# A change to a kernel

A Trainium2 kernel in raw Bass. Each change is traced through the code before it is run; then its result is given, and at the end why.

## The inputs

From the reference program:

~~~python
D_MODEL = 1024
BATCH = 1
SEQ = 256
DEPTH = 2
HEAD_DIM = 64
N_SB_HEADS = 12
SB_WIDTH = N_SB_HEADS * HEAD_DIM
N_MEM_HEADS = 4
MEM_WIDTH = N_MEM_HEADS * HEAD_DIM
MEM_TOKENS = 256
MIX_WIDTH = SB_WIDTH + MEM_WIDTH
POOL_WINDOWS = (2, 4, 8, 16)
N_POOL_GROUPS = len(POOL_WINDOWS)
POOL_WIDTH = SB_WIDTH
POOL_GROUP = POOL_WIDTH // N_POOL_GROUPS
D_FF = -(-8 * D_MODEL // (3 * 256)) * 256
SB_BLOCK = 128
N_A_LAYERS = DEPTH // 2
N_B_LAYERS = DEPTH - N_A_LAYERS
EPS = 1e-6
DEPTH_2 = 1
N_HEADS_A = 8
N_IDX_HEADS = 8
IDX_DIM = 32
TOPK_TOKENS = 256
N_HEADS_B = 8
N_KV_GROUPS_B = 2
HEADS_PER_GROUP = N_HEADS_B // N_KV_GROUPS_B
CMP_BLOCK = 32
CMP_STRIDE = 16
CMP_HIDDEN = 128
SLC_BLOCK = 64
N_SLC_BLOCKS = 16
WINDOW = 512
FORCED_SCORE = 1.0e4
N_BUCKETS = 32
MAX_DISTANCE = 128
D_FF_2 = 4 * D_MODEL
Q_BLOCK_A = 128
Q_BLOCK_B = 64
W_QA = N_HEADS_A * HEAD_DIM
W_KA = HEAD_DIM
W_VA = HEAD_DIM
W_QI = N_IDX_HEADS * IDX_DIM
W_KI = IDX_DIM
W_WI = N_IDX_HEADS
def setup_inputs(seed=0):
    out = dict(first_inputs(seed))
    for name, value in second_inputs(seed + 1).items():
        if name != "x":
            out[name + "_2"] = value
    return out
def setup_inputs(seed=0):
    import zlib
    import numpy as np
    out = dict(_drawn_inputs(seed))
    spreads = {}
    factors = {'mem_norm': 8.0,
     'kv_norm': 2.841,
     'b_norm_mix': 4.897,
     'norm_mix_2': 3.283,
     'cmp_pe_k_2': 8.0,
     'cmp_pe_v_2': 3.078,
     'norm_mlp_2': 3.141,
     'norm_final_2': 2.727}
    for name, (base, spread) in spreads.items():
        noise = np.random.default_rng([zlib.crc32(name.encode()), seed]).standard_normal(out[name].shape)
        drawn = base * np.exp(spread * noise) if base else spread * noise
        out[name] = __import__('jax').numpy.asarray(drawn.astype(out[name].dtype))
    for name, factor in factors.items():
        out[name] = (out[name] * factor).astype(out[name].dtype)
    return out
~~~

## The kernel

This version passes the check below. Parts that the changes do not touch are left out, as marked.

~~~python
import math
from contextlib import ExitStack
import numpy as np
import concourse.bass as bass
from concourse import mybir
S = 256
D = 1024
P = 128
KC = D // P
FF1 = 2816
FF2 = 4096
SB = 768
HD = 64
# ... lines 14 to 17 left out
NEG = -1.0e30
TAKEN = -3.0e38
TABLE_J0 = 255
PAD = 16
# ... lines 22 to 32 left out
U0, G0, EMPTIED_BY, PAIR = {}, {}, [], []
# ... lines 34 to 38 left out
    for _k in range(_g):
# ... lines 40 to 42 left out
for _n, _c, _g, _e in JOBS:
    for _k in range(_g):
        if _n in QUADS:
            PAIRS[G0[_n] + _k] = ((0, 1), (2, 3))[_k % 2]
        if _n in ("a_down", "b_down"):
            PAIR[G0[_n] + _k] = 2 + _k
            PAIRS[G0[_n] + _k] = (2 + _k,)
def emptied(g, engine):
    return EMPTIED_BY[:g + 1].count(engine)
GAMMAS = ["mem_norm", "a_norm_mix", "a_norm_ffn", "kv_norm", "b_norm_mix", "b_norm_ffn", "norm_mix_2",
          "norm_mlp_2", "final_norm"]
GCOL = {n: 8 * i for i, n in enumerate(GAMMAS)}
NGROW = 8 * len(GAMMAS) + SB // P
NORMS = ["a_mix", "mem", "a_ffn", "b_mix", "b_ffn", "final1", "mix2", "mlp2", "final2"]
NORM = {n: i for i, n in enumerate(NORMS)}
SET = {n: i for i, n in enumerate(["a_mix", "mem", "a_ffn", "b_mix", "b_ffn", "mix2", "branches", "mlp2"])}
HALF = {n: i for i, n in enumerate(["in", "a_out", "a_down", "q", "b_out", "b_down", "branch_a", "out2", "down2"])}
A0 = {"mem_a": 0, "mem_b": 4, "nsa": 8, "dsa": 24}
O0 = {"mem_a": 0, "sb": 2, "mem_b": 8, "nsa": 10, "dsa": 14}
def build(nc, A):
# ... lines 63 to 65 left out
    with ctx:
        def sem(name):
            return ctx.enter_context(nc.semaphore(name))
        first = (nc.sbuf_base + 511) // 512 * 512
        plan = {"at": 0}
        def place(name, cols, dt=fp32, at=None):
            if at is None:
                at = plan["at"]
                plan["at"] += cols
            return nc.alloc_sbuf_tensor_at(name, [P, cols], dt, offset=first + 4 * at)
# ... lines 76 to 81 left out
        m_hi = place("m_hi", KC * S, f32r)
        m_lo = place("m_lo", KC * S, f32r)
# ... lines 84 to 92 left out
        kvm = place("kvm", 2 * 2 * 512)
# ... lines 94 to 107 left out
        assert first + 4 * plan["at"] <= nc.sbuf_usable_end, (first + 4 * plan["at"], nc.sbuf_usable_end)
        cur = {"at": r1}
        def over(name, cols):
            t = place(name, cols, at=cur["at"])
            cur["at"] += cols
            assert cur["at"] <= r2, name
# ... lines 114 to 141 left out
        cur["at"] = r1
        strip = over("strip", 16 * 384)
        front = over("front", 2 * W_FRONT)
# ... lines 145 to 151 stand in the diff
        s_gact, s_gdve = sem("groups_emptied_act"), sem("groups_emptied_dve")
        s_x, s_mem, s_cst, s_pin, s_out = (sem(n) for n in ("x_loaded", "mem_loaded", "consts_loaded",
                                                                  "pool_loaded", "out_stored"))
# ... lines 155 to 162 left out
        s_blank, s_gw, s_rT0, s_rb0 = (sem(n) for n in ("window_blanks", "group_weights_split", "mixer_rms_turned",
                                                        "mixer_rms_rows"))
        s_ghi, s_glo = sem("grouped_hi"), sem("grouped_lo")
        s_qk, s_qkc = sem("qk_transposed"), sem("qk_copied")
        s_lg, s_m, s_e, s_p = sem("logits"), sem("row_max"), sem("exps"), sem("probs")
        s_pt, s_ptc, s_pv = sem("probs_transposed"), sem("probsT_copied"), sem("values_mixed")
        s_ohi, s_olo = sem("pair_hi"), sem("pair_lo")
        s_z, s_abs, s_sbe, s_sbl, s_tri, s_wt, s_sbpv = (sem(n) for n in ("sb_scores", "sb_negated", "sb_log1p",
            "sb_softplus", "sb_summed", "sb_weights", "sb_mixed"))
        s_neg, s_ptd = sem("sb_mask_rounded"), sem("probsT_copied_dve")
        s_rTq, s_rbq = sem("query_rms_turned"), sem("query_rms_rows")
        s_sg, s_hb, s_ht, s_hhi, s_hlo = (sem(n) for n in ("gate_act", "hidden", "hidden_transposed",
                                                         "hidden_hi", "hidden_lo"))
# ... lines 176 to 202 left out
        def ch(t, c, n=1):
            return t[:, c * S:(c + n) * S]
        def chT(t, c, T):
            return t[:, c * S + T * P:c * S + (T + 1) * P]
        def bank(b, lo=0, hi=512):
            return ps[:, b, lo:hi]
        def both(t, cols, lo, n=512):
            return t[:, 0:2 * cols].rearrange("p (t n) -> p t n", t=2)[:, :, lo:lo + n]
        def pair_banks(q, lo=0, hi=512):
            return ps[:, 2 * q:2 * q + 2, lo:hi]
        def quad_banks(k, lo=0, hi=512):
            return ps[:, 4 * k:4 * k + 4, lo:hi]
        def slot(t, k, lo=0, hi=1024):
# ... lines 216 to 225 left out
        rst = {n: tiny[:, 160 + 2 * i:162 + 2 * i] for i, n in enumerate(NORMS + ["front"])}
        rms_rows = kvm[:, 0:S]
# ... lines 228 to 243 left out
        per = cw[0:32, 578:706]
        stack = cw[0:60, 706:736]
        acc = pb[0:60, 0:512]
        def x2(n, z=None):
            v = m_hi[:, 966 * n:966 * n + 960].rearrange("p (j z c) -> p j z c", j=16, z=2)
# ... lines 249 to 254 left out
        dup = kvm[:, 0:2 * 768]
        def prob_of(p, e, lo, hi):
            return prob[:, 768 * (p % 2) + 384 * e + lo:768 * (p % 2) + 384 * e + hi]
# ... lines 258 to 261 left out
        def mem_probs(stage, h, lo=0, hi=512):
            return memP[stage][:, 512 * h + lo:512 * h + hi]
        def mem_probsT(h, lo=0, hi=512):
# ... lines 265 to 272 stand in the diff
        def _(sp):
            def x_half(nb):
# ... lines 275 to 321 left out
            for j in range(2):
                load(U0["front_a"] + j, 0, A["front"][j * P:(j + 1) * P, :])
# ... lines 324 to 333 left out
        def _(pool):
# ... lines 335 to 347 left out
            for g, w in enumerate(WINDOWS):
                for t in range(w - 1):
                    blank(early[:, PAD * g + t:PAD * g + t + 1], float(w) / (t + 1))
            assert blanks[0] == N_BLANK
            pool.wait_ge(s_pin, 16)
            for n, (rows, part, at) in enumerate(GROUP_PARTS):
# ... lines 354 to 363 left out
            nc.gpsimd.memset(stage[0:16, 0:512], NEG).then_inc(s_tab, 1)
            pool.wait_ge(s_tab, 1)
            pool.wait_ge(s_tin, 16)
            for n, (lo, hi) in enumerate(BUCKETS):
# ... lines 368 to 379 left out
            for n, kv in enumerate(("k", "v")):
                pool.dma_start(per[16 * n:16 * n + 16, :], A[f"cmp_pe_{kv}_2"].rearrange("(j r) d -> j (r d)", r=2))\
                    .then_inc(s_ind, 16)
                pool.dma_start(w2[:, HD * n:HD * n + HD], A[f"cmp_w2_{kv}_2"]).then_inc(s_ind, 16)
# ... lines 384 to 388 left out
            pool.wait_ge(s_gact, emptied(G0["front"] + 1, "act"))
            copied(X_KC, C_KC + HD, -HD, HD)
            copied(X_VC, C_VC + HD, -HD, HD)
            pool.wait_ge(s_gact, emptied(G0["front"] + 2, "act"))
            copied(X_KA, C_KA, 0, HD)
            copied(X_KI, C_KI, 0, 32)
            copied(X_KS, C_KS + HD, -HD, HD)
            pool.wait_ge(s_gact, emptied(G0["front_rest"], "act"))
            copied(X_KW, C_KW + HD, -HD, HD)
            pool.wait_ge(s_sel, 1)
            for h in range(8):
                if h == 6:
                    pool.wait_ge(s_m, A0["nsa"] + 16)
                for T, (lo, hi) in enumerate(CAUSAL):
# ... lines 403 to 410 left out
        def _(act):
# ... lines 412 to 418 left out
            def split_hi(us, i=0, n=UNIT):
# ... lines 420 to 422 left out
                A_(ring(w_hi, us)[:, 0:n], ring(raw, us)[:, 0:n], ACT.Copy).then_inc(s_hi, 1)
# ... lines 424 to 432 left out
            def transposed_hi(k, dsts, banks):
                for r in banks:
                    act.wait_ge(s_tp, 4 * k + r + 1)
                    for j in range(2):
                        for g, hi in dsts:
                            c = 2 * r + j
                            src = bank(4 + r, S * j, S * j + S)
                            if g is None:
                                ins = A_(ch(hi, c), src, ACT.Copy)
                            else:
                                ins = A_(ch(hi, c), src, ACT.Copy, scale=gam[:, g + c:g + c + 1])
                    ins.then_inc(s_nhi, 1)
            def enter_norm(norm, prev, set_, dsts, following, rows_first=False, squares_first=False):
# ... lines 446 to 451 left out
                act.wait_ge(s_gdve, emptied(G0[prev], "dve"))
# ... lines 453 to 456 left out
                act.wait_ge(s_gdve, emptied(G0[prev] + 1, "dve"))
# ... lines 458 to 466 left out
            def mem_copy(stage, p):
                act.wait_ge(s_pt, A0[stage] + 2 * p + 1)
                A_(mem_probsT(2 * p), bank(MEM_L[p]), ACT.Copy).then_inc(s_ptc, 1)
            def mem_hi(stage, p):
                pair_hi((O0[stage] + p, 6 + p), s_pv, A0[stage] + 2 * p + 2, a_hi if stage == "mem_a" else m_hi)
# ... lines 472 to 478 stand in the diff
            def presplit(name):
                for j in range(2):
# ... lines 481 to 484 left out
            def empty_group(g, view, norm, func=ACT.Copy, hi=512):
# ... lines 486 to 488 left out
                ins.then_inc(s_gact, 1)
            k_x, k_m = SET["a_mix"], SET["mem"]
            to_a, to_m = [(GCOL["a_norm_mix"], a_hi)], [(GCOL["mem_norm"], m_hi)]
            def part_hi(n, us=0):
# ... lines 493 to 497 left out
                A_(w_hi[:, v], raw[:, v], ACT.Copy).then_inc(s_hi if n == 3 else s_inh, 1)
# ... lines 499 to 516 left out
            A_(root_rows[:, :], bank(4, 0, S), ACT.Copy).then_inc(s_rb0, 1)
            split_hi(U0["mem_a"])
            act.wait_ge(s_idn, 2)
            A_(ident_r[:, :], ident[:, :], ACT.Copy).then_inc(s_idr, 1)
# ... lines 521 to 528 left out
            empty_group(G0["mem_a"], both(kvm[:, 0:1024], 512, 0), "mem")
            def grouped_hi(c):
                act.wait_ge(s_grp, c + 1)
                g = 8 * len(GAMMAS) + c
                A_(ch(a_hi, c), bank(c % 2, 0, S), ACT.Copy, scale=gam[:, g:g + 1]).then_inc(s_ghi, 1)
            def q_copy(k, dst, b, scale):
                act.wait_ge(s_qk, k)
                A_(dst, bank(b), ACT.Copy, scale=scale).then_inc(s_qkc, 1)
            q_copy(1, mkTA[:, :], 5, 1.0)
            split_hi(U0["a_out"])
            for n in range(2):
                act.wait_ge(s_pool, 4 * n + 4)
                A_(pool_hi[:, 3 * S * n:3 * S * n + 3 * S].rearrange("p (c n) -> p c n", n=S),
                   windows(win_u)[:, 3 * n:3 * n + 3, PAD:], ACT.Copy).then_inc(s_poolh, 1)
# ... lines 543 to 556 left out
            empty_group(G0["mem_b"], both(kvm[:, 1024:2048], 512, 0), "mem")
# ... lines 558 to 560 left out
            def rms_rows_copy(n):
                act.wait_ge(s_rT, n)
                A_(rms_rows, bank(4, 0, S), ACT.Copy).then_inc(s_rb, 1)
            def corrections(job, counted, bs, b_of):
                if not isinstance(b_of, int) or b_of >= 2:
                    act.wait_ge(s_gdve, emptied(G0[job] - 1, "dve") + b_of - 1)
                A_(slices(slot(mlp_b, bs % 2)), quad_banks(bs % 2, S, 2 * S), ACT.Copy).then_inc(s_cor, 1)
            def gated_act(name, done, norm):
                def body(bs, i, entry=False):
# ... lines 570 to 581 left out
                    A_(h_hi[:, bass.ds(512 * bs + 1024 * i, 512)], slot(mlp_a, bs % 2, 512, 1024), ACT.Copy).then_inc(s_hhi, 1)
# ... lines 583 to 620 left out
            A_(rms_rows, bank(4, 0, S), ACT.Copy).then_inc(s_rbq, 1)
# ... lines 622 to 624 left out
            A_(sb_neg_r[:, :].rearrange("p (z n) -> p z n", z=2), sb_neg, ACT.Copy).then_inc(s_neg, 1)
# ... lines 626 to 644 left out
            def sb_weights(p):
# ... lines 646 to 648 left out
                A_(sbW[:, 768 * (p % 2):768 * (p % 2) + 768].rearrange("p (z n) -> p z n", z=2),
                   ps[:, SB_BANK[p % 3]:SB_BANK[p % 3] + 2, 0:384], ACT.Exp).then_inc(s_wt, 1)
            def sb_hi(p):
                pair_hi((O0["sb"] + p, p), s_sbpv, p + 1)
# ... lines 653 to 691 left out
            def cmp_copy(n):
                act.wait_ge(s_mm, U0[("cmp_k", "cmp_v")[n]] + 1)
                A_(acc[:, 256 * n:256 * n + 256], ps[0:60, 7, 256 * n:256 * n + 256], ACT.Copy).then_inc(s_acc, 1)
            def x2_hi(n):
                act.wait_ge(s_x2p, n + 1)
                A_(x2(n, 0), x2_tokens(n), ACT.Copy).then_inc(s_x2h, 1)
# ... lines 698 to 703 left out
            A_(peT, bank(4, 0, 32), ACT.Copy).then_inc(s_pec, 1)
# ... lines 705 to 709 left out
            q_copy(6, ch(TT, 8, 2), 4, 1.0)
            q_copy(7, ch(TT, 10, 2), 5, 1.0)
            cmp_copy(0)
            split_hi(U0["front_a"])
# ... lines 714 to 719 left out
            split_hi(U0["front_a"] + 1)
            act.wait_ge(s_gact, emptied(G0["front_rest"], "act"))
# ... lines 722 to 730 left out
            q_copy(8, ch(TT, 4, 2), 6, HD ** -0.5)
            q_copy(9, ch(TT, 6, 2), 5, HD ** -0.5)
            act.wait_ge(s_cmpp, 1)
            A_(kcmpT, bank(7, 0, 30), ACT.Copy)
            A_(vcmp, bank(7, 128, 256), ACT.Copy).then_inc(s_cmpc, 1)
            split_hi(U0["gates"] + 1)
            q_copy(10, ch(TT, 12, 2), 4, 1.0)
            front_block("front_a", 0, U0["front_a"] + 2, 0)
            q_copy(11, ch(TT, 14, 2), 7, 1.0)
            act.wait_ge(s_clm, 1)
            A_(pc_v, pc_v, ACT.Exp).then_inc(s_cex, 1)
            split_hi(U0["gates"] + 2)
            def gate_block(b):
                act.wait_ge(s_mm, U0["gates"] + 2 * b + 2)
# ... lines 745 to 750 stand in the diff
                        act.wait_ge(s_pt, a0 + 2 * p - 3 + e)
                        A_(probT_of(p - 2, e), bank(TB + e, 0, 384), ACT.Copy).then_inc(s_ptc, 1)
                if p < n:
                    for e in range(2):
                        a = a0 + 2 * p + e
                        act.wait_ge(s_m, a + 1)
                        for T, (lo, hi) in enumerate(CAUSAL):
                            v = prob_of(p, e, lo, hi)
# ... lines 759 to 761 left out
                if p == 0:
                    q_copy(12, ch(TT, 0, 2), 6, HD ** -0.5)
                if p == 1:
                    q_copy(13, ch(TT, 2, 2), 7, HD ** -0.5)
                    act.wait_ge(s_cpt, 1)
# ... lines 767 to 774 stand in the diff
            for n in (1, 0):
                v = both(gates, 2 * D, D * n, D)
# ... lines 777 to 784 left out
            def up2(bs, i, qs=(0, 1)):
# ... lines 786 to 791 left out
                A_(h_hi[:, bass.ds(1024 * bs + 2048 * i, 1024)], slot(mlp_a, bs % 2), ACT.Copy).then_inc(s_hhi, 1)
# ... lines 793 to 801 left out
            def last_squares(T):
                for n, (lo, hi) in enumerate(LAST_COLUMNS[T]):
                    act.wait_ge(s_xadd, 2 * T + n + 1)
                    A_(tok(kvm, D, T)[:, lo:hi], tok(x_sb, D, T)[:, lo:hi], ACT.Square, scale=D ** -0.5,
# ... lines 806 to 809 left out
            def last_rows(T):
# ... lines 811 to 813 left out
                A_(v, v, ACT.Copy, scale=rst["final2"][:, T:T + 1]).then_inc(s_fin2, 1)
# ... lines 815 to 819 left out
        def _(dve):
# ... lines 821 to 836 left out
            def inverse_rms(name, tile=None):
                at = slice(0, 2) if tile is None else slice(tile, tile + 1)
# ... lines 839 to 851 left out
            def transposed_lo(k, dsts, banks):
                for r in banks:
                    dve.wait_ge(s_nhi, 4 * k + r + 1)
                    for j in range(2):
                        for g, hi, lo in dsts:
                            c = 2 * r + j
                            src, h = bank(4 + r, S * j, S * j + S), ch(hi, c).bitcast(fp32)
                            if g is None:
                                ins = V.tensor_tensor(ch(lo, c), src, h, ALU.subtract)
                            else:
                                ins = V.scalar_tensor_tensor(ch(lo, c), src, gam[:, g + c:g + c + 1], h,
# ... lines 863 to 880 left out
            def enter_norm(norm, prev, units, set_, dsts, following, sum_first=False):
# ... lines 882 to 895 left out
                if following in ("a_gu", "b_gu"):
                    inverse_rms(norm).then_inc(s_rst, 1)
# ... lines 898 to 907 stand in the diff
                ins.then_inc(s_dve, 1)
                return chain[0]
            def mem_max(stage, h):
                dve.wait_ge(s_lg, A0[stage] + h + 1)
# ... lines 912 to 923 left out
            def mem_lo(stage, p):
                pair_lo((O0[stage] + p, 6 + p), *((a_hi, a_lo) if stage == "mem_a" else (m_hi, m_lo)))
# ... lines 926 to 935 left out
            to_a, to_m = [(GCOL["a_norm_mix"], a_hi, a_lo)], [(GCOL["mem_norm"], m_hi, m_lo)]
# ... lines 937 to 967 left out
            V.scalar_tensor_tensor(qTA[:, :].rearrange("p (z n) -> p z n", z=2),
                                   bank(right + 1).rearrange("p (z n) -> p z n", z=2), HD ** -0.5, rows_over(2),
                                   ALU.mult, ALU.mult).then_inc(s_gdve, 1)
            split_lo(U0["mem_a"] + 1)
            dve.wait_ge(s_gdve, emptied(G0["in"] + 1, "dve"))
# ... lines 973 to 982 left out
            ends = early[:, :].rearrange("p (g n) -> p g n", n=PAD)
            for sums, rows, c0, g in ((SA, slice(0, P), 0, 0), (SA, slice(0, 64), 1, 0),
                                      (SB_, slice(64, P), 1, 1), (SB_, slice(0, P), 2, 1)):
                v = sums[rows, c0:c0 + 4:3, PAD:2 * PAD]
                marked(V.tensor_tensor(v, v, ends[rows, g:g + 3:2], ALU.mult))
# ... lines 988 to 1001 left out
            def grouped_lo(c):
                dve.wait_ge(s_ghi, c + 1)
                g = 8 * len(GAMMAS) + c
                V.scalar_tensor_tensor(ch(a_lo, c), bank(c % 2, 0, S), gam[:, g:g + 1], ch(a_hi, c).bitcast(fp32),
# ... lines 1006 to 1028 left out
            def gated_dve(name, done, norm):
                def body(bs, i, entry=False):
# ... lines 1031 to 1041 left out
                    dve.wait_ge(s_gdve, emptied(G0[name] - 1, "dve") + b_of + 1)
# ... lines 1043 to 1155 left out
            def x2_assemble(n):
                dve.wait_ge(s_x2t, n + 1)
                for par in range(2):
                    for g in range(2):
                        z = S * (g ^ par)
                        src = ps[64 * par:64 * par + 64, 5 + n, z + par:z + par + 1]
# ... lines 1162 to 1178 left out
            dve.wait_ge(s_gact, emptied(G0["front"] + 2, "act"))
            V.tensor_scalar(wi.rearrange("p (t n) -> p t n", t=2), both(front, W_FRONT, C_WI, 8), (8 * 32) ** -0.5, None,
                            ALU.mult).then_inc(s_wi, 1)
            split_lo(U0["front_a"])
            def index_sum(h):
                dve.wait_ge(s_rl, h + 1)
                dve.wait_ge(*((s_ac, h) if h else (s_wi, 1)))
                for T, (lo, hi) in enumerate(CAUSAL):
# ... lines 1187 to 1198 left out
            split_lo(U0["front_a"] + 1)
            dve.wait_ge(s_gbe, 1)
            link(V.tensor_scalar(gb, gb, -NEG, 1.0, ALU.min, ALU.add))
# ... lines 1202 to 1216 left out
            n, a0 = len(CAUSAL_PAIRS), A0["nsa"]
            replaced = 0
            def top_found():
                if replaced:
                    dve.wait_ge(s_dve, replaced)
                for T, (lo, hi) in enumerate(CAUSAL):
                    ins = V.max(top8[:, 8 * T:8 * T + 8], sc[:, lo:hi])
                return marked(ins)
            def top_taken(found):
                dve.wait_ge(s_dve, found)
                for T, (lo, hi) in enumerate(CAUSAL):
# ... lines 1228 to 1231 left out
            for T, (lo, hi) in enumerate(CAUSAL):
# ... lines 1233 to 1237 left out
            for T in range(2):
                for odd in range(2):
                    v = pc[:, 256 * T:256 * T + 256].rearrange("p (h z n) -> p h z n", h=4, z=2)[:, :, odd, 0:15]
                    at = (8 + odd) * 384 + 224 + 128 * T
                    b_ = strip[:, at:at + 1]
                    b_ = bass.AP(b_.tensor, b_.offset, [b_.ap[0], [768, 4], [-16, 15]])
                    src = bank(5 + odd, 60 * T, 60 * T + 60).rearrange("p (h n) -> p h n", h=4)
                    ins = V.tensor_tensor(v, src, b_, ALU.add)
# ... lines 1246 to 1253 left out
            for _k in range(TOPS_AHEAD):
# ... lines 1255 to 1258 left out
            link(V.reciprocal(crec, csum))
            dve.wait_ge(s_gb, 1)
            link(V.tensor_tensor(crec.rearrange("p (t n) -> p t n", t=2), crec.rearrange("p (t n) -> p t n", t=2),
# ... lines 1262 to 1267 stand in the diff
                        a = a0 + 2 * p + e
                        if p >= 2:
# ... lines 1270 to 1280 stand in the diff
                    found = top_found()
                    if k + 1 < TOP_STEPS[p]:
# ... lines 1283 to 1287 left out
                if p < n:
                    inverted = []
                    for e in range(2):
                        dve.wait_ge(s_e, a0 + 2 * p + e + 1)
                        inverted.append(marked(V.reciprocal(rrec[e], rsum[e])))
                    for e in range(2):
                        dve.wait_ge(s_dve, inverted[e])
                        for T, (lo, hi) in enumerate(CAUSAL):
                            v, r = prob_of(p, e, lo, hi), rrec[e][:, T:T + 1]
                            if u["gate"] is None:
                                ins = V.tensor_scalar(v, v, r, None, ALU.mult)
                            else:
# ... lines 1300 to 1307 stand in the diff
                    dve.wait_ge(s_dve, replaced)
                    V.tensor_scalar(sel[:, 0:384], sc[:, 0:384], TAKEN, NEG, ALU.not_equal, ALU.mult).then_inc(s_sel, 1)
# ... lines 1310 to 1319 left out
            for nb in range(2):
# ... lines 1321 to 1324 left out
                dve.wait_ge(s_gdve, emptied(G0["branch_a"] + nb, "dve"))
# ... lines 1326 to 1333 left out
            def up2(bs, i, qs=(0, 1)):
# ... lines 1335 to 1342 left out
                dve.wait_ge(s_gdve, emptied(G0["up2"] - 1, "dve") + b_of + 1)
# ... lines 1344 to 1403 left out
        def _(pe):
            MM = nc.tensor.matmul
# ... lines 1406 to 1408 left out
            def pair_free(g, q):
                before = [h for h in range(g) if q in PAIRS[h]]
                if before:
                    e = EMPTIED_BY[before[-1]]
                    pe.wait_ge(s_gact if e == "act" else s_gdve, emptied(before[-1], e))
# ... lines 1414 to 1528 left out
            def x_flips(prev, nb):
                def call():
                    pe.wait_ge(s_gdve, emptied(G0[prev] + nb, "dve"))
# ... lines 1532 to 1551 left out
            def in_slices(us, c, nb, parts, which, start=False, stop=False):
                for s in range(4):
                    b = 2 * PAIR[G0["in"] + nb] + s // 2
                    at = D * (c % 2) + 512 * nb + P * s
                    ins = MM(bank(b, S * (s % 2), S * (s % 2) + S), ring(parts, us)[:, at:at + P], ch(which, c),
# ... lines 1557 to 1610 left out
            def grouped(c):
# ... lines 1612 to 1619 left out
                for pn, (x, w) in enumerate(((pool_hi, g_hi), (pool_hi, g_lo), (pool_lo, g_hi))):
                    for i, (n, at) in enumerate(blocks):
                        k, col = 3 * (c // 3) + n, 7 * P * (c // 3) + at
                        ins = MM(bank(c % 2, 0, S), w[:, col:col + P], x[:, S * k:S * k + S],
# ... lines 1624 to 1630 left out
            def mem_keys(l):
                return lambda c, T: kvm[:, 1024 * l + 512 * T + P * c:1024 * l + 512 * T + P * c + P]
            def mem_logits(stage, p, qT, mkT):
                for T in range(2):
                    for e in range(2):
                        r = slice(64 * e, 64 * e + 64)
                        ins = MM(bank(MEM_L[p] + e, S * T, S * T + S), qT[r, S * p + P * T:S * p + P * T + P],
                                 mkT[r, S * p:S * p + S], start=True, stop=True)
                        if T:
                            ins.then_inc(s_lg, 1)
# ... lines 1641 to 1653 left out
            def mem_values(stage, l, p):
                o = O0[stage] + p
                if o >= 2:
                    pe.wait_ge(s_olo, o - 1)
                pe.wait_ge(s_ptc, A0[stage] // 2 + p + 1)
                pe.wait_ge(s_ptd, A0[stage] // 2 + p + 1)
# ... lines 1660 to 1666 stand in the diff
            memory_piece(0)
            pe.wait_ge(s_gact, emptied(G0["mem_a"], "act"))
            two_chunks(5, mem_keys(0))
# ... lines 1670 to 1690 left out
            def mixed_a(c):
                if c >= 6:
                    pe.wait_ge(s_olo, c - 5)
            wide_job("a_out", 4, AH, need=mixed_a, inside=x_flips("a_out", 0))
            both_parts = a_both[:, :].rearrange("p (z c n) -> p z c n", z=2, n=S)
            def wide_slices(us, c, k, which):
                for s in which:
                    at = 512 * (c % 4) + P * s
                    ins = MM(bank(4 * k + s).rearrange("p (z n) -> p z n", z=2), ring(w_hi, us)[:, at:at + P], both_parts[:, :, c, :],
                             start=c == 0, stop=False)
                return ins
            def narrow_slices(us, c, k, which):
                for s in which:
                    at = 512 * (c % 4) + P * s
                    ins = MM(bank(4 * k + s, 0, S), ring(w_lo, us)[:, at:at + P], ch(a_hi, c), start=False, stop=c == KC - 1)
# ... lines 1706 to 1715 left out
            def first_block(name, set_, prev, turned=None):
                need, us, g = normed(set_), U0[name], G0[name]
                left = PAIR[G0[prev]]
                halves = [(2 * q, 2 * q + 1) for q in (left, 1 - left)]
                pair_free(g, left)
# ... lines 1721 to 1730 left out
                pair_free(g, 1 - left)
# ... lines 1732 to 1745 left out
            def blocks_loop(name, bs, i):
# ... lines 1747 to 1749 left out
                else:
                    pe.wait_ge(s_gdve, emptied(G0[name] - 1, "dve") + b_of - 1)
# ... lines 1752 to 1774 left out
            def b_round(r):
                pe.wait_ge(s_gact, emptied(G0["kv"] + 1, "act"))
# ... lines 1777 to 1827 left out
            def sb_values(p):
                o = O0["sb"] + p
                pe.wait_ge(s_wt, p + 1)
                pe.wait_ge(s_olo, o - 1)
                outs = [ps[64 * e:64 * e + 64, OB + o % 2, 0:S] for e in range(2)]
                for e in range(2):
                    v0 = SB + HD * (2 * p + e)
                    MM(outs[e], tok(kvB, 2 * SB, 0)[:, v0:v0 + HD], sb_half(sbW, p, e, 0, 256), start=True, stop=False)
                for e in range(2):
                    v0 = SB + HD * (2 * p + e)
# ... lines 1838 to 1869 left out
            pe.wait_ge(s_gdve, emptied(G0["q"], "dve"))
# ... lines 1871 to 1876 left out
            def out_piece(c):
# ... lines 1878 to 1882 left out
                pe.wait_ge(s_olo, O0["sb"] + c + 1)
                out_columns(c // 2, 0, (c % 2,))
            for p in range(5):
                sb_sums(p)
                if p == 1:
                    pe.wait_ge(s_gdve, emptied(G0["q"] + 1, "dve"))
# ... lines 1889 to 1909 left out
            pe.wait_ge(s_olo, O0["mem_b"])
# ... lines 1911 to 1914 left out
            pe.wait_ge(s_olo, O0["nsa"])
# ... lines 1916 to 1926 left out
            def cmp_flips():
                pe.wait_ge(s_gact, emptied(G0["front"] + 1, "act"))
# ... lines 1929 to 1955 left out
            def index_products(four):
                if four:
                    pe.wait_ge(s_rl, 4)
                    pe.wait_ge(s_gact, emptied(G0["front_rest"], "act"))
                else:
                    pe.wait_ge(s_gact, emptied(G0["front"] + 2, "act"))
                for T, (lo, hi) in enumerate(CAUSAL):
                    for q in range(4):
                        r = slice(32 * q, 32 * q + 32)
                        c0 = S * (8 + four) + P * T
                        ins = MM(bank(INDEX_BANK[4 * four + q], lo, hi), TT[r, c0:c0 + P], TT[r, 11 * S:11 * S + hi - lo],
# ... lines 1967 to 1975 left out
            def index_inputs():
                pe.wait_ge(s_gact, emptied(G0["front"] + 2, "act"))
# ... lines 1978 to 1983 left out
            def cmp_kv():
                pe.wait_ge(s_gel, 1)
                for q in range(4):
                    MM(ps[32 * q:32 * q + 32, 7, 0:30], w2[:, 32 * (q % 2):32 * (q % 2) + 32], gel[:, 0:30],
                       start=True, stop=True)
                for g in range(2):
                    for q in range(4):
                        ins = MM(ps[32 * q:32 * q + 32, 7, P + HD * g:P + HD * g + HD], cw[:, 30 + 15 * g:62 + 15 * g],
                                 w2[:, HD:2 * HD], start=True, stop=True)
                ins.then_inc(s_cmpp, 1)
            def q_head(slot0, h, T):
                return TT[64 * (h % 2):64 * (h % 2) + 64, S * (slot0 + h // 2) + P * T:S * (slot0 + h // 2) + P * T + P]
            def cmp_logits():
                pe.wait_ge(s_cmpc, 1)
                pe.wait_ge(s_qkc, 9)
                for T in range(2):
                    for h in range(8):
                        c0 = 60 * T + 15 * (h // 2)
                        r = slice(64 * (h % 2), 64 * (h % 2) + 64)
                        ins = MM(bank(5 + h % 2, c0, c0 + 15), q_head(4, h, T),
# ... lines 2004 to 2013 left out
            def front_a_piece(n):
                us, g = U0["front_a"] + n // 4, G0["front_a"]
# ... lines 2016 to 2022 left out
            def gate_piece(n):
                u, k = n // 4, n % 4
                us, g = U0["gates"] + u, G0["gates"] + u // 2
                if n % 8 == 0:
                    group_free(g)
                if k == 0:
                    pe.wait_ge(s_lo, us + 1)
                ins = mult_pieces(us, [(4 * (u % 2) + k, 2 * PAIR[g], 512, 512 * k)], AH, 0, KC - 1)
                if k == 3:
                    ins.then_inc(s_mm, 1)
            for b in range(3):
                group_free(G0["front"] + b)
                for q in range(2):
                    block_unit(U0["front"] + 2 * b + q, 0, q, G0["front"] + b, AH,
                               before={(0, 0): {2: x_flips("b_down", 1)}, (2, 0): {2: cmp_flips, 3: cmp_flips_exchanged}}.get((b, q)),
# ... lines 2038 to 2063 left out
            front_a_piece(7)
            keys(7, C_KW, X_KW, 6)
            pe.wait_ge(s_idr, 1)
# ... lines 2067 to 2079 stand in the diff
                pe.wait_ge(s_ptc, a0 + 2 * p - 4)
                for e in range(2):
                    pe.wait_ge(s_p, a0 + 2 * p + e + 1)
                    for c in range(3):
                        ins = nc.tensor.transpose(bank(TB + e, P * c, P * c + P), prob_of(p, e, P * c, P * c + P),
                                                  ident[:, :])
                    ins.then_inc(s_pt, 1)
            def pair_values(p):
# ... lines 2088 to 2096 stand in the diff
                        q0 = 32 * (h % 4)
                        MM(outs[e], vcmp[q0:q0 + 15, HD * (h // 4):HD * (h // 4) + HD],
                           pct[q0:q0 + 15, S * (h // 4):S * (h // 4) + S], start=True, stop=False)
                for e in range(2):
                    MM(outs[e], v[0], probT_of(p, e)[:, 0:S], start=u["first"] and not u["cmp"], stop=False)
                for e in range(2):
                    MM(outs[e][:, P:S], v[1], probT_of(p, e)[:, S:S + P], start=False, stop=u["last"])\
                        .then_inc(s_pv, 1)
# ... lines 2105 to 2138 stand in the diff
            pe.wait_ge(s_olo, O0["dsa"] + 4)
            def mix_flips(nb):
                def call():
# ... lines 2142 to 2167 left out
    of = np.where(n < 16, n, np.minimum(large, 31))
# ... lines 2169 to 2174 left out
MEM_OUT = {0: 6, 1: 4, 8: 6, 9: 4}
CAUSAL = ((0, 128), (128, 384))
# ... lines 2177 to 2179 left out
def units_of(o0, chunk0, heads):
    out = []
    for h, branches in enumerate(heads):
        for n, b in enumerate(branches):
            end = h % 2 == 1 and n == len(branches) - 1
            out.append({"bias": None, "sel": False, "gate": None, "cmp": False, "head": h, "first": n == 0,
                        "last": n == len(branches) - 1, "pair": (o0 + h // 2, h % 2 == 0 and n == 0),
                        "end": (o0 + h // 2, chunk0 + h // 2) if end else None, **b})
    return out
CAUSAL_PAIRS = []
for _h in range(0, 8, 2):
    _out = O0["nsa"] + _h // 2
    CAUSAL_PAIRS += [
        {"head": _h, "bias": 8 + _h, "gate": 8 + _h, "sel": False, "cmp": True, "q": 4,
         "k": (12 + _h // 4, 13 - _h // 4),
         "v": C_VS + HD * (_h // 4), "out": _out, "first": True, "last": False, "end": None},
        {"head": _h, "bias": 8 + _h, "gate": 16 + _h, "sel": False, "cmp": False, "q": 4,
         "k": (14 + _h // 4, 15 - _h // 4),
         "v": C_VW + HD * (_h // 4), "out": _out, "first": False, "last": True, "end": (_out, 4 + _h // 2)}]
for _h in range(0, 8, 2):
# ... lines 2200 to 2212 stand in the diff
    i = np.arange(P)
    le = (i[:, None] < i[None, :]).astype(np.float32)
    one = np.ones((P, P), np.float32)
    tri = -(i[:, None] >= i[None, :]).astype(np.float32)
    neg = np.where(le > 0, 0.0, NEG).astype(np.float32)
# ... lines 2218 to 2220 left out
    for g, w in enumerate((2, 4, 8, 16)):
        m = ((t[None, :] - t[:, None] >= 0) & (t[None, :] - t[:, None] < w)) / np.minimum(t + 1, w)[None, :]
        pool[:, :, g, :] = (m - np.eye(S)).reshape(2, P, S)
    causal = np.where(t[None, :] <= t[:, None], 0.0, NEG).astype(np.float32)
# ... lines 2225 to 2277 left out
~~~

## The check

Each version is built for the chip and then run in the instruction-level simulator with its race detector on. The run must end, and the outputs must be finite and agree with the reference within bounds. A version can fail by a data race, a semaphore race, a deadlock, NaN or inf, wrong values, a read of memory that it has not written, or a refusal by the build. The simulator fills memory that was never written with NaN and refuses most reads of bytes that still belong to an earlier tile.

## Change 1, to the kernel above

~~~diff
--- before.py
+++ after.py
@@ -145,7 +145,7 @@
         TT = over("TT", 16 * S)
         prob = over("prob", 2 * 2 * 384)
         ps = ctx.enter_context(nc.psum_tensor("ps", [P, 8, 512], fp32))
-        L0, TB, OB = 4, 6, 2
+        TB, OB = 6, 2
         s_raw = [sem(f"raw_loaded{i}") for i in range(NRAW)]
         s_xl, s_inl, s_inh, s_ino = sem("x_left_loaded"), sem("first_half_loaded"), sem("first_parts_hi"), sem("first_parts_lo")
         s_hi, s_lo, s_mm = sem("hi_split"), sem("lo_split"), sem("unit_multiplied")
@@ -265,8 +265,13 @@
             return (pb, pt)[h // 2][:, 512 * (h % 2) + lo:512 * (h % 2) + hi]
         def sb_half(t, p, e, lo=0, hi=384):
             return t[:, 768 * (p % 2) + 384 * e + lo:768 * (p % 2) + 384 * e + hi]
-        def out_bank(o):
-            return MEM_OUT[o] if o in MEM_OUT else 2 + o % 2
+        def out_of(o):
+            if o >= O0["nsa"]:
+                return bank(OB, S * (o % 2), S * (o % 2) + S)
+            return bank(MEM_OUT[o] if o in MEM_OUT else OB + o % 2, 0, S)
+        def logits_of(p, e, T):
+            b, at = LOGITS_AT[p % 2][e][T]
+            return bank(b, at, at + P * (T + 1))
         block = ctx.enter_context(nc.Block())
         PASSES = ((0, 0), (0, 1), (1, 0))
         @block.sync
@@ -472,7 +477,7 @@
             def pair_hi(end, sem_, val, into=m_hi):
                 o, c = end
                 act.wait_ge(sem_, val)
-                A_(ch(into, c), bank(out_bank(o), 0, S), ACT.Copy).then_inc(s_ohi, 1)
+                A_(ch(into, c), out_of(o), ACT.Copy).then_inc(s_ohi, 1)
             act.wait_ge(s_gamT, 1)
             A_(gam[:, 0:NGROW], bank(0, 0, NGROW), ACT.Copy).then_inc(s_gam, 1)
             act.wait_ge(s_gam, 1)
@@ -745,6 +750,9 @@
                 empty_group(G0["gates"] + b, both(gates, 2 * D, 512 * b), "front")
             n, a0 = len(CAUSAL_PAIRS), A0["nsa"]
             for p in range(n + 3):
+                if p >= 4 and p % 2 == 0:
+                    for end in ends_of(p - 4):
+                        pair_hi(end, s_pv, a0 + 2 * p - 4)
                 if 2 <= p < n + 2:
                     act.wait_ge(s_pv, a0 + 2 * p - 6)
                     for e in range(2):
@@ -767,8 +775,6 @@
                     A_(pct[:, :], bank(6), ACT.Copy).then_inc(s_cptc, 1)
                 if p in GATE_EMPTY:
                     gate_block(GATE_EMPTY[p])
-                if p >= 3 and CAUSAL_PAIRS[p - 3]["end"] is not None:
-                    pair_hi(CAUSAL_PAIRS[p - 3]["end"], s_pv, a0 + 2 * p - 4)
                 if p in GATE_SPLIT:
                     split_hi(U0["gates"] + GATE_SPLIT[p])
             act.wait_ge(s_gact, emptied(G0["gates"] + 3, "act"))
@@ -898,10 +904,10 @@
                 split_lo(U0[following] + 2)
                 if following not in ("a_gu", "b_gu"):
                     inverse_rms(norm).then_inc(s_rst, 1)
-            def pair_lo(end, hi=m_hi, lo=m_lo):
+            def pair_lo(end, hi=m_hi, lo=m_lo, his=0):
                 o, c = end
-                dve.wait_ge(s_ohi, o + 1)
-                V.tensor_tensor(ch(lo, c), bank(out_bank(o), 0, S), ch(hi, c).bitcast(fp32),
+                dve.wait_ge(s_ohi, max(o + 1, his))
+                V.tensor_tensor(ch(lo, c), out_of(o), ch(hi, c).bitcast(fp32),
                                 ALU.subtract).then_inc(s_olo, 1)
             def marked(ins):
                 chain[0] += 1
@@ -1262,6 +1268,10 @@
                                  gb.rearrange("p (t n) -> p t n", t=2)[:, :, 0:8], ALU.mult))
             V.tensor_tensor(pc_v, pc_v, per_row(crec), ALU.mult).then_inc(s_cp, 1)
             for p in range(n + 3):
+                if p >= 4 and p % 2 == 0:
+                    ends = ends_of(p - 4)
+                    for end in ends:
+                        pair_lo(end, his=ends[-1][0] + 1)
                 if p < n:
                     u = CAUSAL_PAIRS[p]
                     for e in range(2):
@@ -1270,11 +1280,11 @@
                             dve.wait_ge(s_pt, a - 3)
                         if u["sel"]:
                             dve.wait_ge(s_selb, u["bias"] + e + 1)
-                        dve.wait_ge(s_lg, a + 1)
+                        dve.wait_ge(s_lg, a + 1 if p < 2 else a0 + 2 * (p | 1) + 2)
                         for T, (lo, hi) in enumerate(CAUSAL):
                             b0 = 384 * (u["bias"] + e) + TABLE_J0 + 128 * T
                             b_ = sel_strip(u["bias"] + e, lo, hi) if u["sel"] else strip[:, b0:b0 - (hi - lo):-1]
-                            ins = V.tensor_tensor_reduce(prob_of(p, e, lo, hi), bank(L0 + e, lo, hi), b_, -1.0, -NEG,
+                            ins = V.tensor_tensor_reduce(prob_of(p, e, lo, hi), logits_of(p, e, T), b_, -1.0, -NEG,
                                                          ALU.add, ALU.min, nmax[e][:, T:T + 1])
                         ins.then_inc(s_m, 1)
                 for k in range(TOP_STEPS.get(p, 0)):
@@ -1300,8 +1310,6 @@
                                 g = 24 * T + u["gate"] + e
                                 ins = V.tensor_scalar(v, v, r, gb[:, g:g + 1], ALU.mult, ALU.mult)
                         ins.then_inc(s_p, 1)
-                if p >= 3 and CAUSAL_PAIRS[p - 3]["end"] is not None:
-                    pair_lo(CAUSAL_PAIRS[p - 3]["end"])
                 if p in TOP_STEPS:
                     replaced = top_taken(found)
                 if p == max(TOP_STEPS):
@@ -1660,7 +1668,7 @@
                 for M in range(2):
                     for e in range(2):
                         v0 = 1024 * l + 512 * M + 256 + HD * (2 * p + e)
-                        ins = MM(ps[64 * e:64 * e + 64, out_bank(o), 0:S], kvm[:, v0:v0 + HD],
+                        ins = MM(out_of(o)[64 * e:64 * e + 64], kvm[:, v0:v0 + HD],
                                  mem_probsT(2 * p + e, S * M, S * M + S), start=(M == 0), stop=(M == 1))
                         if M:
                             ins.then_inc(s_pv, 1)
@@ -2067,13 +2075,13 @@
             n, a0 = len(CAUSAL_PAIRS), A0["nsa"]
             def pair_logits(p):
                 u = CAUSAL_PAIRS[p]
-                if p:
+                if p < 2 or p % 2 == 0:
                     pe.wait_ge(s_m, a0 + 2 * p)
                 for T, (lo, hi) in enumerate(CAUSAL):
                     for e in range(2):
                         k0 = S * u["k"][e]
                         k_ = TT[64 * e:64 * e + 64, k0:k0 + hi - lo]
-                        ins = MM(bank(L0 + e, lo, hi), q_head(u["q"], u["head"] + e, T), k_, start=True, stop=True)
+                        ins = MM(logits_of(p, e, T), q_head(u["q"], u["head"] + e, T), k_, start=True, stop=True)
                         if T:
                             ins.then_inc(s_lg, 1)
             def pair_transposes(p):
@@ -2088,9 +2096,9 @@
                 u = CAUSAL_PAIRS[p]
                 o, v = u["out"], [tok(front, W_FRONT, T)[:, u["v"]:u["v"] + HD] for T in range(2)]
                 pe.wait_ge(s_ptc, a0 + 2 * p - 2)
-                if u["first"]:
-                    pe.wait_ge(s_olo, o - 1)
-                outs = [ps[64 * e:64 * e + 64, OB + o % 2, 0:S] for e in range(2)]
+                if p % 2 == 0:
+                    pe.wait_ge(s_olo, o)
+                outs = [out_of(o)[64 * e:64 * e + 64] for e in range(2)]
                 if u["cmp"]:
                     for e in range(2):
                         h = u["head"] + e
@@ -2105,34 +2113,35 @@
             gate_piece(0)
             pe.wait_ge(s_clr, 1)
             pe.wait_ge(s_qkc, 10)
+            pe.wait_ge(s_gact, emptied(G0["front_a"], "act"))
             pair_logits(0)
             gate_piece(1)
             gate_piece(2)
-            pe.wait_ge(s_gact, emptied(G0["front_a"], "act"))
             queries(6, C_QA)
             pe.wait_ge(s_qkc, 11)
             pair_logits(1)
             gate_piece(3)
             gate_piece(4)
             queries(7, C_QA + 256)
-            pair_logits(2)
             gate_piece(5)
             cmp_transposes()
             gate_piece(6)
+            gate_piece(7)
+            pair_logits(2)
+            pair_logits(3)
             pe.wait_ge(s_cptc, 1)
             pe.wait_ge(s_qkc, 13)
-            left = list(range(7, 32))
-            for p in range(n):
+            for p in range(0, n, 2):
                 pair_transposes(p)
-                first, then = PIECES.get(p, (2, 0))
-                for _k in range(first):
-                    gate_piece(left.pop(0))
+                gate_piece(8 + 2 * p)
+                pair_transposes(p + 1)
+                for k in range(3):
+                    gate_piece(9 + 2 * p + k)
                 pair_values(p)
-                for _k in range(then):
-                    gate_piece(left.pop(0))
-                if p + 3 < n:
-                    pair_logits(p + 3)
-            assert not left
+                pair_values(p + 1)
+                if p + 4 < n:
+                    pair_logits(p + 4)
+                    pair_logits(p + 5)
             pe.wait_ge(s_olo, O0["dsa"])
             pe.wait_ge(s_m, a0 + 2 * n)
             wide_job("branch_b", 2, MH, c0=4)
@@ -2200,13 +2209,15 @@
     _out = O0["dsa"] + _h // 2
     CAUSAL_PAIRS.append({"head": _h, "bias": _h, "gate": None, "sel": True, "cmp": False, "q": 0, "k": (10, 10), "v": C_VA,
                          "out": _out, "first": True, "last": True, "end": (_out, _h // 2)})
+def ends_of(p):
+    return [u["end"] for u in CAUSAL_PAIRS[p:p + 2] if u["end"] is not None]
 FRONT_BLOCKS = (2, 3, 1)
 INDEX_BANK = (3, 6, 4, 5, 0, 6, 4, 5)
-GATE_EMPTY = {2: 0, 5: 1, 9: 2, 13: 3}
+GATE_EMPTY = {1: 0, 5: 1, 9: 2, 13: 3}
 GATE_SPLIT = {1: 3, 3: 4, 5: 5, 7: 6, 9: 7, 10: 8, 11: 9}
 TOP_STEPS = {p: 1 for p in range(6)}
 TOPS_AHEAD = 2
-PIECES = {0: (1, 0), 1: (3, 0), 2: (3, 0)}
+LOGITS_AT = ((((4, 0), (3, 0)), ((5, 0), (5, 256))), (((4, 128), (4, 256)), ((5, 128), (3, 256))))
 assert TOPS_AHEAD + sum(TOP_STEPS.values()) == S // 4 // 8
 def _constants():
     import math
~~~

### Trace

1. Hunks in order.
 - `L0` goes; `TB, OB = 6, 2` stay.
 - `out_of(o)`: from o=10 on, both parities live in bank 2 (columns 0:256 or 256:512). `logits_of` takes its place from `LOGITS_AT` in banks 3, 4, 5.
 - ACT `pair_hi` reads `out_of`. Its call moves to the head of even p>=4 for `ends_of(p - 4)`.
 - DVE `pair_lo` gets `his` and moves alike. The `s_lg` wait changes for p>=2.
 - `mem_values` writes `out_of(o)[64e:64e+64]`.
 - PE: `s_m` wait only for p<2 or even p; `s_olo` wait is `o` on even p; the `front_a` wait moves before `pair_logits(0)`; the loop steps by two pairs.
 - `GATE_EMPTY` puts block 0 at p=1.

2. Do logits regions overlap? Even p: e0 has (4,0:128) and (3,0:256); e1 has (5,0:128) and (5,256:512). Odd p: e0 has (4,128:256) and (4,256:512); e1 has (5,128:256) and (3,256:512). They are disjoint, and each stays in one bank. Widths `P * (T + 1)` are 128 and 256, equal to `hi - lo` of `CAUSAL`. Each is a single start/stop matmul, so a cleared written-bit harms no sum.

3. PE write against DVE read by bank. The Trainium skill (PSUM page) says PE and DVE may not use one bank and quadrant together.
 - p=0: issue order is bank 4, 5, 3 (inc), 5 (inc). At `s_lg` a0+1 DVE reads 4 and 3 while PE can still write only 5. Matmuls complete in order by the TensorE page.
 - p=1: PE waits `s_m` a0+2, so both p=0 reads are over. Order is 4, 5, 4 (inc), 3 (inc). DVE e=0 reads 4 while PE writes 3.
 - p=2,3: PE waits `s_m` a0+4. Pair 3 has no wait of its own, but DVE p=2 waits `a0 + 2 * (p | 1) + 2` = a0+8, the last increment of pair 3.
 - p=4,5: PE waits a0+8, DVE waits a0+12. p=10,11: PE waits a0+20, DVE waits a0+24. All meet exactly.

4. Who held bank 3 before `pair_logits(0)`? Index product 0 used it, but `index_products(1)` waits `s_rl` 4. Outputs of sb are covered by the earlier `s_olo` O0["nsa"]. If `front_a` sits there, the moved `s_gact` wait closes it. On ACT the emptying follows `q_copy(10)`, whose product PE has already waited for, and precedes `s_clm`; it needs nothing from pair 0. Banks 4 and 5 keep `s_clr` 1 and `s_qkc` 10.

5. Bank 2, two outputs in one bank. `pair_values(0)` starts o=10, and `pair_values(1)` adds with start False; no bank 2 matmul stands between. `values(2)` writes o=11 in the other half and clears the bits, after `s_olo` >= 11, when out 10 has been read by both engines. `values(8)` waits 14, so out 13 is done; `values(9)` starts o=15 after o=14 is complete, so cleared bits cost nothing.
 Reads: ACT p=12 waits `s_pv` a0+20, past values(9). DVE `pair_lo` for 14 waits `max(15, 16)`, so ACT has finished reading 15 too; ACT and DVE never read bank 2 together. `values(10)` waits 16, reached at DVE p=12. p=14 does outs 16, 17 with `s_pv` a0+24; `range(n + 3)` reaches 14.

6. Counts of `s_ptc`: mem gives 4, then 2 per pair. transposes(p) wants 4+2p, so all copies of pair p-1; values(p) wants 6+2p, copies of pair p.

7. Deadlock, first trips. Before the loop pair_logits(2) wants `s_m` a0+4; DVE p=1 needs only pair_logits(1) and ACT p=0 exps. `s_cptc` and `s_qkc` 13 come at ACT p=1 from `s_m` a0+4 and `s_cpt`, both earlier on PE. gate_block(0) at p=1 needs pieces 0..7; `gate_piece(7)` is now ahead of the loop.
 PE p=0: transposes(0) needs `s_p` a0+2 from DVE p=0. `gate_piece(8)` frees its group after ACT p=1. transposes(1) needs ACT p=2's copy, whose `s_pv` wait a0-2 is met. values(1) needs ACT p=3; its path runs through DVE p=2, which waits `s_pt` a0+2 and `s_lg` a0+8, both issued. pair_logits(4) needs DVE p=3: `s_pt` a0+4 from transposes(1). No cycle.

8. Middle trip, PE p=2. ACT p=4 first does out 10 with `s_pv` a0+4, already issued by values(1). Then it copies pair 2 from transposes(2). DVE p=4 lowers out 10, so values(2)'s 11 comes. Piece 16 at PE p=4 wants block 1 emptied at ACT p=5, which needs pieces 12..15 from PE p=2 and `s_m` a0+12. pair_logits(4) and (5) have given those.

9. Late trips. Pieces 8+2p..11+2p for p=0..10 even give 8..31, one unit each, none lost. Piece 24 at p=8 wants block 2 at ACT p=9: unit 5 came at PE p=6, and DVE p=9 needs transposes(7), issued at PE p=6, and logits 9, issued at PE p=4. Block 3 at ACT p=13 needs piece 31 at PE p=10, after transposes(11), whose copy of pair 10 is at ACT p=12.
 Suspicion: could `split_hi(gates+9)` at ACT p=11 want unit 7? Piece 31 follows transposes(11) here, which needs ACT p=12. In the old order piece 31 also stood behind transposes(11), so a two-slot ring would have stopped the passing version; the ring must be deeper, needing at most unit 6, done at PE p=8. The ring depth line itself is left out.

10. Moving gate_block(0) from p=2 to p=1 drops ACT's waits `s_pt` a0+2 and `s_m` a0+6. `gates` may overlie other data; its placement is left out. At p=1 ACT has seen `s_cpt` and the unit holding piece 7, so PE is past the queries and cmp transposes; DVE is past its p=1 maxima. Banks 0..1 readers are guarded by `group_free`. The printed lines show no live reader.

11. `prob` is two-deep: DVE p waits `s_pt` a-3, the transposes of p-2. `probT_of` is two-deep: ACT p waits `s_pv` a0+2p-6, values of p-4. Both survive the pairing. The k slots of pairs 2 and 3 (12/13, 14/15) are covered by `s_qkc` 11. dsa queries are covered by 13.

12. Tail. `branch_b` waits `s_olo` 14 and `s_m` a0+24. Outs 16 and 17 may still be read from bank 2, but the old schedule also left bank 2 in use there, so `branch_b` must lie in other banks; its pair number is left out. The final chunks wait `s_olo` dsa+4.

13. Names: `ends_of` and `LOGITS_AT` are module-level. `out_of(o)[64 * e:64 * e + 64]` indexes only dim 0 of a two-dim view, a plain partition slice. DVE reads one PSUM input with an SBUF strip, which is legal. A remaining hidden use of `L0` or `out_bank` cannot be seen.

14. Weighing: no fault found. The riskiest access is DVE's p>=2 read of banks 3 to 5 beside PE's odd-pair logits, closed by `a0 + 2 * (p | 1) + 2`; next is shared bank 2, closed by `pe.wait_ge(s_olo, o)` and `his`. The forecast is a pass, with residual doubt over the unseen placement of `gates` and the hidden lines.

Verdict before the run: it passes the check (chance of passing: 84 in 100).

### Result

The version failed with a data race.

~~~text
PsumBankConflict: PSUM bank conflict (core 0): PE WRITE(ps) and the earlier PE WRITE(ps) both use PSUM bank 3, partitions 0-31, and nothing orders them: the earlier instruction is PE instruction #3519 and engine PE is only synchronized with PE instructions through #3478. PSUM collision: two Tensor Engine matmuls from different row tiles (stationary operands at SBUF partitions 0 and 64, tiling mode 64x128) write the same PSUM bank quadrant (partitions 0-127 and 0-127) without ordering. The PE array runs different row tiles of one tiling mode concurrently; on trn2 this is NRT error 1004 (PSUM_COLLISION) at 4 or more fp32 columns per matmul and silently wrong sums at 1-2 columns.
Prior Instruction I-6585 :  PE Matmult out=[dt.float32@ps_set+1536:[[4096, 128], [1, 256]]] in=[dt.float32@TT_104_set+3072:[[4096, 64], [1, 256]], dt.float32@TT_104_set+1408:[[4096, 64], [1, 128]]] start_tensor_calc=True stop_tensor_calc=True tile_size=(64, 128) tile_position=(0, 0)  update:S[logits]++1
Current Instruction I-6590 :  PE Matmult out=[dt.float32@ps_set+1792:[[4096, 128], [1, 256]]] in=[dt.float32@TT_104_set+265984:[[4096, 64], [1, 256]], dt.float32@TT_104_set+263552:[[4096, 64], [1, 128]]] start_tensor_calc=True stop_tensor_calc=True tile_size=(64, 128) tile_position=(64, 0)  update:S[logits]++1
~~~

## Trying a fix

The message names two PE writes to bank 3. Prior I-6585 writes offset 1536, columns 0:256, with keys at 3072 (slot 12): pair 2, e=0, T=1, row tile 0. Current I-6590 writes 1792, columns 256:512, with keys in slot 15: pair 3, e=1, T=1, row tile 64. `LOGITS_AT` puts both in bank 3, where `bank(L0 + e, lo, hi)` kept one row tile per bank. The new guard `if p < 2 or p % 2 == 0:` leaves odd pairs from 3 on without any wait. Disjoint columns do not help. Each row tile needs 768 columns, so three banks force one shared bank. A repair can complete the even pair before its partner's logits. A wait on `s_lg` for `a0 + 2 * p` does so and serves pairs 3, 5, 7, 9, 11.

~~~diff
--- before.py
+++ after.py
@@ -2078,4 +2078,6 @@
                 if p < 2 or p % 2 == 0:
                     pe.wait_ge(s_m, a0 + 2 * p)
+                else:
+                    pe.wait_ge(s_lg, a0 + 2 * p)
                 for T, (lo, hi) in enumerate(CAUSAL):
                     for e in range(2):
~~~

Before odd pair p exactly `a0 + 2 * p` increments of `s_lg` exist, all from matmuls already issued, so the wait cannot deadlock and later increments follow it. Pair 1 and the even pairs already wait on `s_m`, whose reads follow the earlier logits. Banks 4 and 5 each keep one row tile. The remaining risk is a second fault that this one hid: shared bank 2, `gates` placement, or `branch_b` banks. A pass is likely. Chance of passing: 84 in 100.

The patched version passed the check.

The run confirms that a PE wait between the two bank 3 writers cures the fault; the patched version was not run on a chip. The wait orders more than needed. The conflict asks only that the odd `e=1`, `T=1` product follow the even `e=0`, `T=1` product. The patch holds all four odd products behind the whole even pair and gives up their overlap. The wait could stand just before that last product, with count `a0 + 2 * p - 1`.

## Why change 1 failed

The deciding rule is in the Trainium skill's PSUM page: matmuls from different row tiles may not access one bank at the same time, and software has to keep them apart. Before the change, `bank(L0 + e, lo, hi)` tied each bank of the pair logits to one value of `e`, so `pair_logits` never put both row tiles into one bank. Pairs 0 and 1 stay apart in the failing version through the wait for `s_m` at a0+2.

No wait or drain in the failing version keeps the two writes apart. Where such writes do meet, the PSUM page measured error 1004 at 4 or more fp32 columns per matmul, and these write 256.

The trace in hindsight. Step 3 is where the trace went wrong. It wrote "Pair 3 has no wait of its own" and then checked only DVE against PE. It leaned on "Matmuls complete in order" and never compared two PE writes with each other. Completion order does not license this overlap of row tiles.

Step 2 also closed too early. "They are disjoint" and single start/stop products settle data and written bits, not the collision. Listing bank 3's writers with their `64 * e` start partitions, then looking for a PE wait between pairs 2 and 3, would have shown the fault. The same look finds it again at each later odd pair.

Step 4 asked who held bank 3 earlier, but not who shares it within the new layout. Step 14 repeats the omission: it ranks DVE's reads beside PE's writes as the riskiest access, while the PE writes to bank 3 are not on its list.

To carry over. When a change packs outputs of row-tiled matmuls (K of 64 or less) into a shared PSUM bank, list each bank's writers by the start partition of their operands. Two different row tiles of one tiling mode on one bank quadrant need a completion wait or an explicit drain between them, even on one queue and at disjoint columns.
